# A change to a kernel

A Trainium2 kernel in raw Bass. Each change is traced through the code before it is run; then its result is given, and at the end why.

## The inputs

From the reference program:

~~~python
D_MODEL = 1024
BATCH = 1
SEQ = 1024
DEPTH = 2
GRID_W = 64
CTX_LEN = 256
MLA_HEADS = 8
MLA_NOPE = 64
MLA_ROPE = 32
MLA_V = 64
MLA_QK = MLA_NOPE + MLA_ROPE
MLA_WIDTH = MLA_HEADS * MLA_V
Q_RANK = 256
KV_RANK = 128
SC_WIDTH = 256
SC_K = 3
CF_WIDTH = 256
CF_K = 31
D_MIX = MLA_WIDTH + SC_WIDTH + CF_WIDTH
IN_SPLITS = (Q_RANK, KV_RANK, MLA_ROPE, MLA_WIDTH, SC_WIDTH, SC_WIDTH, SC_WIDTH, SC_WIDTH, 2 * CF_WIDTH, CF_WIDTH)
D_IN = Q_RANK + KV_RANK + MLA_ROPE + MLA_WIDTH + 4 * SC_WIDTH + 3 * CF_WIDTH
ROPE_THETA = 10000.0
Q_BLOCK = 128
EPS = 1e-6
LN_EPS = 1e-5
DEPTH_2 = 1
N_MOD = 6
ADA_SCALE = 0.5
DN_ALPHA = (2 * DEPTH_2) ** 0.25
DN_BETA = (8 * DEPTH_2) ** -0.25
SSD_HEADS = 8
SSD_HEAD_DIM = 64
SSD_INNER = SSD_HEADS * SSD_HEAD_DIM
SSD_GROUPS = 2
SSD_STATE = 128
SSD_CONV = 3
SSD_CHUNK = 128
SSD_XBC = SSD_INNER + 2 * SSD_GROUPS * SSD_STATE
RWKV_HEADS = 4
RWKV_HEAD_DIM = 64
RWKV_WIDTH = RWKV_HEADS * RWKV_HEAD_DIM
RWKV_DECAY_LORA = 64
GLA_HEADS = 4
def setup_inputs(seed=0):
    out = dict(first_inputs(seed))
    for name, value in second_inputs(seed + 1).items():
        if name != "x":
            out[name + "_2"] = value
    return out
def setup_inputs(seed=0):
    import zlib
    import numpy as np
    out = dict(_drawn_inputs(seed))
    spreads = {}
    factors = {'ctx': 3.96,
     'q_norm_w': 8.0,
     'kv_norm_w': 6.849,
     'q_head_norm_w': 8.0,
     'k_head_norm_w': 8.0,
     'cf_conv_b': 5.34,
     'cf_ln_w': 6.617,
     'cf_ln_b': 7.927,
     'cf_pw_b': 4.92,
     'ctx_2': 5.488,
     'c_ctx_2': 6.443,
     'ssd_conv_b_2': 23.3,
     'ssd_dt_bias_2': 81.76,
     'ssd_a_log_2': 2.678,
     'ssd_d_2': 38.528,
     'ssd_norm_w_2': 13.641,
     'rwkv_w2_2': 8.0,
     'rwkv_a0_2': 8.0,
     'rwkv_a2_2': 4.832,
     'rwkv_kk_2': 25.874,
     'rwkv_ka_2': 4.675,
     'rwkv_rk_2': 4.234,
     'rwkv_lnx_w_2': 36.89,
     'rwkv_lnx_b_2': 200.0,
     'gla_gu_2': 5.805,
     'gla_gb_2': 4.408,
     'gla_norm_w_2': 29.616,
     'ln2_b_2': 2.804}
    for name, (base, spread) in spreads.items():
        noise = np.random.default_rng([zlib.crc32(name.encode()), seed]).standard_normal(out[name].shape)
        drawn = base * np.exp(spread * noise) if base else spread * noise
        out[name] = jnp.asarray(drawn.astype(out[name].dtype))
    for name, factor in factors.items():
        out[name] = (out[name] * factor).astype(out[name].dtype)
    return out
~~~

## The kernel

This version passes the check below. Parts that the changes do not touch are left out, as marked.

~~~python
from contextlib import ExitStack, nullcontext
import numpy as np
import concourse.bass as bass
from concourse import mybir
F32 = mybir.dt.float32
U32 = mybir.dt.uint32
I32 = mybir.dt.int32
ALU = mybir.AluOpType
ACT = mybir.ActivationFunctionType
AX = mybir.AxisListType
P = 128
NCTX = 256
NX = 1024
T = NCTX + NX
NT = T // P
D = 1024
KT = D // P
HN = 8
QK = 96
# ... lines 20 to 22 left out
CO = 16
XO = 288
# ... lines 25 to 28 left out
XR, HR, ST, WB, WORK, VEC = 0, 10240, 20480, 24576, 24576, 49200
# ... lines 30 to 34 left out
def host_constants():
    parts, at, n = [], {}, 0
# ... lines 37 to 42 left out
        at[name] = (n, a.shape[1])
# ... lines 44 to 66 left out
    for name, C, scale in (("r", RCH, -np.exp(-0.5)), ("g", GCH, 1.0)):
# ... lines 68 to 71 left out
        lo, hi = r % C < C // 2, r % C >= C // 2
# ... lines 73 to 104 left out
    at, n = {}, 0
    for name, a, l in COLUMNS:
        at[name] = n
# ... lines 108 to 120 left out
    def of(self, *scope):
        return Points(self, scope)
class Points:
    def __init__(self, count, scope):
        self.count, self.scope, self.mine = count, scope, 0
    def hit(self, *name):
        c = self.count
        c.n += 1
        self.mine = c.n
        if name:
            c.known[self.scope + name] = c.n
        return c.sem
    def note(self, *name):
        self.count.known[self.scope + name] = self.mine
    def has(self, *name):
        return self.scope + name in self.count.known
    def at(self, *name):
        c = self.count
        return c.sem, (1 if c.dry else c.known[self.scope + name])
    def own(self):
        return self.count.sem, self.mine or max(self.count.n, 1)
# ... lines 142 to 144 left out
    def turn(self, e):
        i, r = self.n % len(self.sems), self.n // len(self.sems)
        if r:
            e.wait_ge(self.sems[i], 16 * r)
    def hit(self, *name):
        i, r = self.n % len(self.sems), self.n // len(self.sems)
        self.n += 1
        self.known[name] = (i, 16 * (r + 1))
        return self.sems[i]
    def at(self, *name):
        i, v = (0, 16) if self.dry else self.known[name]
        return self.sems[i], v
# ... lines 157 to 173 left out
def weave(*lanes):
    lanes = list(lanes)
# ... lines 176 to 179 left out
def staged(*lanes):
    lanes, t = sorted(lanes, key=lambda x: x[0]), 0
    while lanes:
        for lane in list(lanes):
            if lane[0] <= t and next(lane[1], "end") == "end":
                lanes.remove(lane)
        t += 1
def steps(g):
    for _ in g:
        pass
def paced(g, counts):
    for n in counts:
        for _ in range(n):
            if next(g, "end") == "end":
                return
        yield
def build(nc, A, out):
    with ExitStack() as ctx:
        sem = lambda name: ctx.enter_context(nc.semaphore(name))
        ar = ctx.enter_context(nc.sbuf_tensor("arena", [P, ARENA], F32))
        ps = ctx.enter_context(nc.psum_tensor("banks", [P, 8 * 512], F32))
# ... lines 201 to 208 left out
        B = {n: nc.dram_tensor(n, s, F32).ap() for n, s in shapes.items()}
        B["e_d"] = nc.dram_tensor("e_d", [P, 2], I32).ap()
# ... lines 211 to 214 left out
def program(nc, A, B, out, ar, ps, sems, known, pe, dve, act, pool, sp):
    dry = nc is None
    count = lambda name: Count(sems[name], known.setdefault(name, {}), dry)
    TC, VC, SC, GC = (count(f"{n}_done") for n in ("tensor", "vector", "scalar", "gpsimd"))
    landing = lambda name: Landing(sems[name], known.setdefault(name, {}), dry)
    ld, st = landing("loaded"), landing("stored")
    points = lambda *s: (TC.of(*s), VC.of(*s), SC.of(*s), GC.of(*s))
    gates = 0
    def gate(stores=True):
        nonlocal gates
        gates += 1
        for c in (TC, VC, SC, GC):
            if c.n:
                sp.wait_ge(c.sem, c.n)
        for s, v in ld.landed() + (st.landed() if stores else []):
            sp.wait_ge(s, v)
        sp.sem_inc(sems["stage_open"], 1)
        for e in (pe, dve, act, pool):
            e.wait_ge(sems["stage_open"], gates)
    def reg(o, n, p=P):
        return ar[0:p, o:o + n]
    def bank(b, n=512, p=P):
        return ps[0:p, 512 * b:512 * b + n]
    _, cat = host_constants()
# ... lines 239 to 243 left out
    ident, ones = cm("id"), cm("ones")
# ... lines 245 to 252 left out
    X = reg(XR, 10240).rearrange("p (k t) -> p k t", k=KT)
# ... lines 254 to 326 left out
                    e.tensor_copy(self.row[32 * b:32 * b + 2, :], acc[32 * b:32 * b + 2, :]).then_inc(Vn.hit("row", r), 1)
# ... lines 328 to 351 left out
        def __init__(self, sq, rs, mean, banks, opened=None, per_lane=0):
# ... lines 353 to 365 left out
    class normed:
        def __init__(self, S, src, dst, centre, eps, acol, scol, block, room, there, columns=lambda e: None, quick=False):
# ... lines 368 to 413 left out
        def vector(self, e):
            Tn, Vn, Sn, Gn = points(*self.name())
            n, rs, mean = self.n, self.room.rs[:, 0:self.n], self.room.mean
            for _ in range(2 if self.quick else 9):
                yield
            if self.centre:
                mean = mean[:, 0:n]
# ... lines 421 to 423 left out
                e.tensor_scalar(mean, self.bank[:, 0:n], 1.0 / D, None, ALU.mult).then_inc(Vn.hit("mean"), 1)
                e.wait_ge(*Vn.own())
                for k in range(KT):
                    e.tensor_tensor(self.part(self.dst, k), self.part(self.src, k), mean, ALU.subtract).then_inc(Vn.hit("sub", k), 1)
# ... lines 428 to 432 left out
            e.tensor_scalar(rs, self.bank[:, 0:n], 1.0 / D, self.eps, ALU.mult, ALU.add).then_inc(Vn.hit("var"), 1)
# ... lines 434 to 488 left out
                        self.tiles += [(wi, job, o, 0, w_, ti) for ti in job["tiles"]]
# ... lines 490 to 503 left out
    class project:
        def __init__(self, S, plan, src, norms, after, fine=None):
# ... lines 506 to 510 left out
        def bank(self, n):
            return bank(n % 4 if n < self.fine else n % 2)
# ... lines 513 to 519 left out
        def shape(self, n):
# ... lines 521 to 527 left out
        def staged(self, n):
            p, f = self.shape(n)
            return self.stage[self.plan.place[n] % 8][0:p, 0:f]
# ... lines 531 to 631 left out
    u1, kr_d, y_d = B["u1"], B["kr_d"], B["y_d"]
# ... lines 633 to 873 left out
            e.tensor_reduce(hs, b["sq"].rearrange("p (h n) -> p h n", h=HN), AX.X, ALU.add).then_inc(Vn.hit(), 1)
# ... lines 875 to 903 left out
    class first_into:
        def __init__(self, l, last, mod, there, after, room):
# ... lines 906 to 909 left out
            columns = lambda e: e.wait_ge(*VC.of(mod).at("done", 0))
# ... lines 911 to 950 left out
        def convolutions(self, e):
# ... lines 952 to 954 left out
            lo, hi = (XO, XO + NX) if last else (CO, XO + NX)
# ... lines 956 to 1008 left out
    def first_columns(l):
        m, ac = mod_view(l, 24), reg(ACOL, 16).rearrange("p (k c) -> p k c", c=2)
        nwb = col(f"nw{l}", 0, 8).unsqueeze(2).broadcast_to([P, 8, 2])
        def columns(e, Vn, group):
# ... lines 1013 to 1019 left out
        def __init__(self, S, wdram, blocks, m, ready, opened=None):
# ... lines 1021 to 1059 left out
    class conv_end:
# ... lines 1061 to 1072 left out
        def vector(self, e):
            Tn, Vn, Sn, Gn = points(self.S)
            made = lambda *name: SC.of(self.IN).at("out", self.plan.ends[name])
            lo, hi, z, gc, cbuf = self.lo, self.hi, self.z, self.c_gate, self.cbuf
# ... lines 1077 to 1081 left out
            for si, (t0, n) in enumerate(self.segs):
                mean, rs = self.mean[:, 0:n], self.rs[:, 0:n]
# ... lines 1084 to 1086 left out
                e.tensor_scalar(mean, bank(6)[:, 0:n], 1.0 / 256, None, ALU.mult).then_inc(Vn.hit("mean", si), 1)
                e.wait_ge(*Vn.own())
                for ft in range(2):
                    e.tensor_tensor(z[ft][:, t0:t0 + n], z[ft][:, t0:t0 + n], mean, ALU.subtract).then_inc(Vn.hit("sub", si, ft), 1)
                yield
                e.wait_ge(*Tn.at("sq", si))
                e.tensor_scalar(rs, bank(7)[:, 0:n], 1.0 / 256, 1e-5, ALU.mult, ALU.add).then_inc(Vn.hit("var", si), 1)
# ... lines 1094 to 1103 left out
        def gates(self, e):
            Tn, Vn, Sn, Gn = points(self.S)
            made = lambda *name: SC.of(self.IN).at("out", self.plan.ends[name])
            lo, hi, z, gc = self.lo, self.hi, self.z, self.c_gate
# ... lines 1108 to 1174 left out
    def attention(l, last):
        S = f"att{l}"
        Tn, Vn, Sn, Gn = points(S)
        KTt = reg(WORK, 10240, 96).rearrange("p (h t) -> p h t", h=HN)
        V = reg(WORK + 10240, 5120).rearrange("p (j n) -> p j n", j=NT)
# ... lines 1180 to 1191 left out
        turn = {ti: r for r, ti in enumerate(seq)}
        beside = {} if last else {2: 0, 3: 1}
        pairs = [(t, hp) for ti in range(2, NT) for hp in range(0, HN, 2) for t in ((ti, beside[ti]) if ti in beside else (ti,))]
        items = [(ti, hp + i) for ti, hp in pairs for i in range(2)]
# ... lines 1196 to 1198 left out
        parts = lambda n: [(q, j0, min(4, keys(n) - j0)) for q, j0 in enumerate(range(0, keys(n), 4))]
        value = lambda m: bank(6 + m % 2)
        def before(n, q, step=1):
# ... lines 1202 to 1205 left out
        def core_sync(e):
# ... lines 1207 to 1209 left out
            def queries(r):
                row = QK * seq[r]
# ... lines 1212 to 1216 left out
            def gates(r):
# ... lines 1218 to 1320 left out
                    e.tensor_copy(ptr[n % 4][:, P * j0:P * (j0 + jn)], bank(4)[:, 0:P * jn]).then_inc(Vn.hit("turn", n, 1), 1)
# ... lines 1322 to 1345 left out
        class ended:
# ... lines 1347 to 1354 left out
            def columns(self, e, b):
# ... lines 1356 to 1361 left out
    order = [list(range(NT)), [1, 0] + list(range(NT - 1, 1, -1))]
# ... lines 1363 to 1365 left out
    class Bump:
        def __init__(self, o):
            self.o = o
        def __call__(self, n, p=P):
            r = reg(self.o, n, p)
            self.o += n
            assert self.o <= LIM, (self.o, LIM)
            return r
    class Slots:
# ... lines 1375 to 1380 left out
        def of(self, *use):
            return self.banks[self.uses.index(use) % len(self.banks)]
        def free(self, e, Vn, Sn, *use):
# ... lines 1384 to 1390 left out
    def mixers(after):
        ssd, gla = "ssd", "gla"
        al = Bump(0)
        xs = al(5120).rearrange("p (j n) -> p j n", j=NT)
        bt = al(2560).rearrange("p (j n) -> p j n", j=NT)
        Y = al(4096).rearrange("p (j n) -> p j n", j=8)
# ... lines 1397 to 1401 left out
        before = al.o
# ... lines 1403 to 1409 left out
        al = Bump(before)
        gd, gu, gb_, gtmp = al(1280), al(128), [al(128), al(128)], al(2560)
        al = Bump(CB)
        sets = [dict(acs=al(128), q=al(128), k=al(128), kT=al(128), qx=al(512), kx=al(512), sc=al(512), st=al(256), ds=al(256)) for _ in range(2)]
        assert al.o <= CB + 4 * PW
        al = Bump(CB)
        turned = [al(768) for _ in range(5)]
        assert al.o <= CB + 4 * PW
        al = Bump(CB + 8 * PW)
        GY = al(2048).rearrange("p (j n) -> p j n", j=8)
        gla_ = al(2560)
        ssd_w, gla_w, S = al(512), al(256), al(48)
# ... lines 1422 to 1424 left out
        items = [(step, d) for step in range(NT) for d in range(2)]
# ... lines 1426 to 1434 left out
        def hb(a, d, ti, full=True):
# ... lines 1436 to 1500 left out
                e.tensor_tensor(lav[:, d, :, :], ps[:, 2560:3840].rearrange("p (j n) -> p j n", j=NT), gb_[d].unsqueeze(1).broadcast_to([P, NT, P]), ALU.add).then_inc(Vn.hit("gate", d), 1)
# ... lines 1502 to 1580 left out
                e.tensor_tensor(h8(Y[:, ti - 2, :]), h8(xs[:, ti, :]), dsk.unsqueeze(2).broadcast_to([P, 8, 64]), ALU.mult).then_inc(Gn.hit("Y", ti), 1)
# ... lines 1582 to 1616 left out
                        e.tensor_tensor(Y[:, ti - 2, :], Y[:, ti - 2, :], yo, ALU.add).then_inc(Vn.hit("Y", ti, d), 1)
# ... lines 1618 to 1714 left out
                e.tensor_scalar(at(b["st"], cs[0]), GSd, GS[:, go + 4 + cs[0]:go + 5 + cs[0]], None, ALU.mult).then_inc(Vn.hit(), 1)
# ... lines 1716 to 1718 left out
                    e.scalar_tensor_tensor(dst, at(b["st"], c), GG[:, 40 * d + 4 * ti + c:40 * d + 4 * ti + c + 1], at(b["ds"], c), ALU.mult, ALU.add).then_inc(Vn.hit("state"), 1)
# ... lines 1720 to 1754 left out
        class inside:
# ... lines 1756 to 1817 left out
            def scalar(self, e):
                r, ti = self.r, self.ti
                Tn, Vn, Sn, Gn = points("inside", r)
                def wide(u):
# ... lines 1822 to 1861 left out
        def squares_scalar(e, r):
            Tn, Vn, Sn, Gn = points("ends")
            e.wait_ge(*Gn.at("z", r))
            for g in range(2):
                e.activation(end_of[r % 2]["t"][:, 256 * g:256 * g + 256], Y[:, inner[r] - 2, 256 * g:256 * g + 256], ACT.Square, scale=0.5, accum_out=S[:, 6 * r + g:6 * r + g + 1]).then_inc(Sn.hit("square", r), 1)
            yield
        def sums_vector(e, r):
            Tn, Vn, Sn, Gn = points("ends")
            e.wait_ge(*Gn.at("square", r))
            e.tensor_reduce(S[:, 6 * r + 2:6 * r + 6], h4(end_of[r % 2]["q"]), AX.X, ALU.add).then_inc(Vn.hit("sum", r), 1)
            yield
        groups = [(0, 6), (6, 8)]
        def roots_scalar(e, i):
            Tn, Vn, Sn, Gn = points("ends")
            a, b = groups[i]
            e.wait_ge(*Vn.at("var", i))
            e.activation(S[:, 6 * a:6 * b], S[:, 6 * a:6 * b], ACT.Sqrt).then_inc(Sn.hit("root", i), 1)
            yield
        def ends_vector(e):
            Tn, Vn, Sn, Gn = points("ends")
            def variances(i):
# ... lines 1883 to 1886 left out
                e.tensor_scalar(S[:, 6 * a:6 * b], S[:, 6 * a:6 * b], 1.0 / 64, 1e-5, ALU.mult, ALU.add).then_inc(Vn.hit("var", i), 1)
            def inverse(i):
                a, b = groups[i]
                e.wait_ge(*Sn.at("root", i))
                e.reciprocal(S[:, 6 * a:6 * b], S[:, 6 * a:6 * b]).then_inc(Vn.hit("rs", i), 1)
# ... lines 1892 to 1924 left out
        def ends_scalar(e):
            Tn, Vn, Sn, Gn = points("ends")
            for r in range(8):
# ... lines 1928 to 1930 left out
                e.activation(turned[r][:, 0:512], bank(r % 2), ACT.Copy).then_inc(Sn.hit("ssd", r), 1)
                e.wait_ge(*Tn.at("gla", r))
                e.activation(turned[r][:, 512:768], bank(4 + r % 2)[:, 0:256], ACT.Copy).then_inc(Sn.hit("gla", r), 1)
                Sn.note("out", r)
        def store_turned(e, S, r, row0, nk, buf):
            e.wait_ge(*SC.of("ends").at(S, r))
# ... lines 1937 to 1956 left out
        sp.wait_ge(*VC.of("inside", 7).at("sum"))
# ... lines 1958 to 1961 left out
        gate(stores=False)
    def rwkv():
        al = Bump(0)
        RK = al(10240).rearrange("p (j n) -> p j n", j=NT)
        R, K, V, KK = (RK[:, :, 256 * i:256 * i + 256] for i in range(4))
        Y = al(2048).rearrange("p (j n) -> p j n", j=8)
        lo_ = [al(1280) for _ in range(3)]
        BS = al(80)
        rows = al(256 * 9)
        rb = [rows[:, 256 * i:256 * i + 256] for i in range(9)]
        w2, a2, g2 = al(256), al(256), al(256)
        mark = al.o
        mix = "rwkv"
        heads = lambda a: a.rearrange("p (g n) -> p g n", n=64)
        met = []
        for ti in (ti for step in zip(*order) for ti in step):
            if ti not in met:
                met.append(ti)
        def scan_sync(e):
            def load(dst, src, *name):
                ld.turn(e)
                e.dma_start(dst, src).then_inc(ld.hit(mix, *name), 16)
            srcs = [A["rwkv_w0_2"][0, 0], A["rwkv_a0_2"][0, 0], A["rwkv_w0_2"][0, 1], A["rwkv_a0_2"][0, 1], None, A["rwkv_ka_2"][0],
                    A["rwkv_rk_2"][0].rearrange("a b -> (a b)"), A["rwkv_lnx_w_2"][0], A["rwkv_lnx_b_2"][0]]
            parameter = lambda i: row_bcast(e, rb[i], srcs[i], mix, "row", i)
            tile = lambda ti: load(RK[:, ti, :], B["rk_d"][P * ti:P * ti + P, :], "tile", ti)
            assert all(RK.shape[2] * (ti + 1) <= 7680 for ti in met[0:3])
            for i, (nm, dst) in enumerate((("w2", w2), ("a2", a2))):
                load(lo_[i], B["lo_d"][P * i:P * i + P, :], "lo", i)
# ... lines 1991 to 1996 left out
            load(lo_[2], B["lo_d"][256:384, :], "lo", 2)
            load(g2, A["rwkv_g2_2"][0], "g2")
            parameter(7), parameter(8)
        loads = scan_sync(sp)
        next(loads)
        yield
        def there(e, n, *parameters):
            for i in parameters if n < 2 else ():
                e.wait_ge(*ld.at(mix, "row", i))
            step, d = items[n]
            if next(i for i, (s_, f) in enumerate(items) if order[f][s_] == order[d][step]) == n:
                e.wait_ge(*ld.at(mix, "tile", order[d][step]))
        al.o = mark
        z3 = lambda a: a.rearrange("p (g v) -> p g v", g=2)
        h64 = lambda a: a.rearrange("p (h n) -> p h n", n=64)
        both4 = lambda nm: cm(nm).unsqueeze(1).broadcast_to([P, 4, 64])
        LEVELS = (2, 4, 8, 16, 32)
        PERIOD, LONG = 7, 18
        half = [slice(0, 64), slice(64, 128)]
        items = [(step, d) for step in range(NT) for d in range(2)]
# ... lines 2017 to 2022 stand in the diff
                self.tr = al(1024)
                self.aT, self.bT, self.kT, self.rT = (self.tr[:, 256 * j:256 * j + 256].rearrange("p (g t) -> p g t", g=2) for j in range(4))
                self.AB, self.BQ = al(512), al(768)
                self.AN = self.AB[:, 256:512]
                self.BT, self.QK_, self.QB = (self.BQ[:, 256 * j:256 * j + 256] for j in range(3))
                self.TTN, self.XX = al(512), al(256)
                self.TT_, self.TN = self.TTN[:, 0:256], self.TTN[:, 256:512]
                self.am = [al(256), al(256)]
                self.WT, self.X1, self.UB, self.q1 = (al(256) for _ in range(4))
                self.WTv = z3(self.WT)
                self.gs, self.step = al(6), al(2)
                self.gsv = self.gs.rearrange("p (g c) -> p g c", g=2)
                self.sl = Slots([bank(2 * i), bank(2 * i + 1)])
                for n in range(i, len(items), 3):
                    give = self.sl.give
                    give("lo", n), give("cum", n), give("tr", n, 0), give("tr", n, 1)
# ... lines 2039 to 2044 left out
                    give("wt", n, 0), give("wt", n, 1)
        lanes = [lane(i) for i in range(3)]
        def grams(b, want):
            return [((b.bT, b.aT), (b.aT, b.bT)), ((b.kT, b.aT), (b.kT, b.rT), (b.bT, b.rT)) if want else ((b.kT, b.aT),)]
        def pre_tensor(e, n):
            Tn, Vn, Sn, Gn = points("rwkv_scan")
            step, d = items[n]
            b, f, hp, ti, want = lanes[n % 3], d == 0, half[d], order[d][step], wanted(step, d)
            sl, tok, v = b.sl, slice(P * ti, P * ti + P), V[:, ti, :]
            o = sl.of("lo", n)
            sl.free(e, Vn, Sn, "lo", n)
            if n == 0:
                for name in (("lo", 0), ("lo", 1), ("w2",), ("a2",)):
                    e.wait_ge(*ld.at(mix, *name))
            op = e.matmul(o[:, 0:256], lo_[0][hp, tok], w2[hp, :], start=True, stop=True)
            op = e.matmul(o[:, 256:512], lo_[1][hp, tok], a2[hp, :], start=True, stop=True)
            op.then_inc(Tn.hit("lo", n), 1)
# ... lines 2062 to 2064 left out
            sl.free(e, Vn, Sn, "cum", n)
# ... lines 2066 to 2081 left out
            for gi, grp in enumerate(grams(b, want)):
                e.wait_ge(*Sn.at("free", "tr", n, gi))
# ... lines 2084 to 2093 left out
            for li, s_ in enumerate(LEVELS):
# ... lines 2095 to 2107 left out
                e.wait_ge(*Sn.at("free", "x", n, s_))
# ... lines 2109 to 2114 left out
                if s_ == 2:
# ... lines 2116 to 2118 left out
                    e.wait_ge(*Vn.at("free", "gram", n, 1, 1))
# ... lines 2120 to 2132 left out
            op.then_inc(Tn.hit("wt", n), 1)
            e.wait_ge(*Sn.at("free", "x1", n))
# ... lines 2135 to 2140 left out
        def pre_vector(e, n):
# ... lines 2142 to 2146 left out
            e.wait_ge(*Tn.at("lo", n))
            if n >= 3 and wanted(*items[n - 3]):
                e.wait_ge(*Gn.at("q1", n - 3))
            e.tensor_tensor(b.la2, sl.of("lo", n), rows[:, 512 * d:512 * d + 512], ALU.add).then_inc(Vn.hit("free", "lo", n), 1)
# ... lines 2151 to 2153 left out
            e.scalar_tensor_tensor(b.kd, b.aa, 1.0, rb[5], ALU.subtract, ALU.mult).then_inc(Vn.hit(), 1)
# ... lines 2155 to 2158 left out
            e.scalar_tensor_tensor(b.acs, b.sg, float(np.exp(-0.5)), sl.of("cum", n)[:, 0:256], ALU.mult, ALU.add).then_inc(Vn.hit("free", "cum", n), 1)
            if n >= 2:
                e.tensor_tensor(b.step.unsqueeze(2), lanes[(n - 2) % 3].gsv[:, :, 0:1], b.gsv[:, :, 1:2], ALU.mult).then_inc(Vn.hit("step", n), 1)
            yield
            if n >= 3:
                e.wait_ge(*Vn.at("chain_end", n - 3))
# ... lines 2165 to 2171 left out
            if want:
                e.wait_ge(*Gn.at("q1", n))
                e.tensor_reduce(BS[:, 40 * d + 4 * ti:40 * d + 4 * ti + 4], h4(b.q1), AX.X, ALU.add).then_inc(Vn.hit("bonus", n), 1)
            yield
            for gi, grp in enumerate(grams(b, want)):
# ... lines 2177 to 2182 left out
                for pa in range(2):
                    e.tensor_tensor(dst[:, pa], sl.of("gram", n, gi, pa)[:, 0:P * w_].rearrange("p (q g n) -> p q g n", q=w_, g=2), msk, ALU.mult).then_inc(Vn.hit("free", "gram", n, gi, pa), 1)
# ... lines 2185 to 2200 left out
        def pre_scalar(e, n):
# ... lines 2202 to 2216 left out
            e.wait_ge(*Vn.at("free", "cum", n))
# ... lines 2218 to 2220 left out
            if n >= 3:
                e.wait_ge(*Tn.at("end", n - 3))
            for q in range(2):
                w_ = 512 if want or q == 0 else 256
                e.wait_ge(*Tn.at("tr", n, q))
                e.activation(b.tr[:, 512 * q:512 * q + w_], sl.of("tr", n, q)[:, 0:w_], ACT.Copy).then_inc(Sn.hit("free", "tr", n, q), 1)
# ... lines 2227 to 2229 left out
            for li, s_ in enumerate(LEVELS):
                e.wait_ge(*Tn.at("x", n, li))
                e.activation(b.XX, sl.of("x", n, s_)[:, 0:256], ACT.Copy).then_inc(Sn.hit("free", "x", n, s_), 1)
                yield
                if s_ == 2:
                    e.wait_ge(*Tn.at("x1", n))
                    e.activation(b.X1, sl.of("x1", n)[:, 0:256], ACT.Copy).then_inc(Sn.hit("free", "x1", n), 1)
                yield
            e.wait_ge(*Tn.at("ub", n))
            for c, tp in enumerate(half):
                e.activation(b.WTv[:, :, tp], sl.of("wt", n, c)[:, 0:P].rearrange("p (g t) -> p g t", g=2), ACT.Copy, scale=-1.0).then_inc(Sn.hit("turned", n, c), 1)
            for c, tp in enumerate(half):
                e.activation(b.UB[tp, :], sl.of("wt", n, c)[tp, 256:512], ACT.Copy, scale=-1.0).then_inc(Sn.hit("free", "wt", n, c), 1)
            yield
        def pre_gpsimd(e, n):
            Tn, Vn, Sn, Gn = points("rwkv_scan")
            step, d = items[n]
            b, f, ti, want = lanes[n % 3], d == 0, order[d][step], wanted(step, d)
            def masked(li):
                if li >= 2:
                    e.wait_ge(*Tn.at("x", n, li - 2))
                e.tensor_tensor(h64(b.am[li % 2]), h64(b.AN), both4(("lvl" if f else "lvu") + str(LEVELS[li])), ALU.mult).then_inc(Gn.hit("am", n, li), 1)
            yield
            yield
            there(e, n, 6)
            e.wait_ge(*Vn.at("kd", n))
            if want:
                if n >= 3 and wanted(*items[n - 3]):
                    e.wait_ge(*Vn.at("bonus", n - 3))
                e.tensor_tensor(b.q1, R[:, ti, :], b.kd, ALU.mult).then_inc(Gn.hit(), 1)
                e.wait_ge(*Gn.own())
                e.tensor_tensor(b.q1, b.q1, rb[6], ALU.mult).then_inc(Gn.hit("q1", n), 1)
            yield
            yield
            yield
            e.wait_ge(*Vn.at("free", "gram", n, 0, 1))
            masked(0)
            yield
            masked(1)
            yield
            for li, s_ in enumerate(LEVELS):
                yield
                if li < 3:
                    masked(li + 2)
                yield
            yield
# ... lines 2276 to 2285 left out
        def chain_tensor(e, n):
            Tn, Vn, Sn, Gn = points("rwkv_scan")
            step, d = items[n]
            b, s, ti, want = lanes[n % 3], chains[d], order[d][step], wanted(step, d)
            v, o = V[:, ti, :], s.bank
            yield
            for ci, c in enumerate(s.chunks):
                tp = half[c]
                e.wait_ge(*Sn.at("turned", n, 1))
                if n >= 2:
                    e.wait_ge(*Vn.at("chain_end", n - 2))
                e.wait_ge(*(Vn.at("zt", n, ci) if n >= 2 or ci else Vn.at("cleared")))
                for g in range(2):
                    op = e.matmul(o[tp, P * g:P * g + P], b.WTv[:, g, tp], z3(s.zt[step % 2][ci])[:, g, :], start=True, stop=True)
                op.then_inc(Tn.hit("u", n, ci), 1)
                yield
                e.wait_ge(*Vn.at("u", n, ci))
                if not last_chunk(step, ci):
                    for g in range(2):
                        for first, (lhs, rhs) in enumerate(((b.ka, v), (b.be, s.U))):
                            for pa in range(2):
                                h = 2 * g + pa
                                hs_ = slice(64 * h, 64 * h + 64)
                                op = e.matmul(o[half[pa], 256 + 64 * g:320 + 64 * g], lhs[tp, hs_], rhs[tp, hs_], start=not first, stop=bool(first))
                    op.then_inc(Tn.hit("dz", n, ci), 1)
                yield
            if want:
                e.wait_ge(*Vn.at("scaled", n))
                e.wait_ge(*Vn.at("read", n))
                for g in range(2):
                    for cj, c in enumerate(s.chunks):
                        op = e.matmul(o[half[c], P * g:P * g + P], b.rT[:, g, half[c]], z3(s.zt[step % 2][cj])[:, g, :], start=True, stop=False)
                    for h in (2 * g, 2 * g + 1):
                        hs_ = slice(64 * h, 64 * h + 64)
                        for lhs, rhs in ((b.QK_, v), (b.QB, s.U)):
                            for tp in half:
                                op = e.matmul(o[tp, hs_], lhs[tp, hs_], rhs[tp, hs_], start=False, stop=lhs is b.QB and h % 2 == 1)
                op.then_inc(Tn.hit("end", n), 1)
            else:
                Tn.note("end", n)
            yield
        def chain_vector(e, n):
            Tn, Vn, Sn, Gn = points("rwkv_scan")
            step, d = items[n]
            b, s, ti, want = lanes[n % 3], chains[d], order[d][step], wanted(step, d)
            there = 2 * order[1 - d].index(ti) + 1 - d
            zt = s.zt[step % 2]
            yield
            for ci, c in enumerate(s.chunks):
                tp = half[c]
                e.wait_ge(*Tn.at("u", n, ci))
                e.wait_ge(*Sn.at("free", "wt", n, 1))
                e.tensor_tensor(s.U[tp, :], s.bank[tp, 0:256], b.UB[tp, :], ALU.add).then_inc(Vn.hit("u", n, ci), 1)
                yield
                if not last_chunk(step, ci):
                    e.wait_ge(*Tn.at("dz", n, ci))
                    for pa in range(2):
                        pr_ = half[pa]
                        e.tensor_tensor(z3(s.Z)[pr_, :, pr_], z3(zt[ci])[pr_, :, pr_], s.bank[pr_, 256:384].rearrange("p (g v) -> p g v", g=2), ALU.add).then_inc(Vn.hit(), 1)
                    Vn.note("read", n)
                    into, by = (s.zt[1 - step % 2][0], lanes[(n + 2) % 3].step.unsqueeze(2)) if ci else (zt[1], b.gsv[:, :, 2:3])
                    e.wait_ge(*Vn.own())
                    if ci:
                        e.wait_ge(*Vn.at("step", n + 2))
                        e.tensor_tensor(z3(into), z3(s.Z), by.broadcast_to([P, 2, P]), ALU.mult).then_inc(Vn.hit("zt", n + 2, 0), 1)
                    else:
                        e.wait_ge(*Sn.at("gs", n))
                        e.tensor_tensor(z3(into), z3(s.Z), by.broadcast_to([P, 2, P]), ALU.mult).then_inc(Vn.hit("zt", n, 1), 1)
                        Vn.note("scaled", n)
                    Vn.note("chain_end", n)
                yield
            if want:
                e.wait_ge(*Tn.at("end", n))
                if there < n:
                    e.wait_ge(*Vn.at("chain_end", there))
                e.tensor_tensor(Y[:, ti - 2, :], Y[:, ti - 2, :], s.bank[:, 0:256], ALU.add).then_inc(Vn.hit("chain_end", n), 1)
            yield
        def stages(pre, then=None):
            lanes_ = [(PERIOD * n, pre(n)) for n in range(len(items))]
            return lanes_ + [(PERIOD * n + LONG, then(n)) for n in range(len(items))] if then else lanes_
        def clear(e):
            Tn, Vn, Sn, Gn = points("rwkv_scan")
            for s in chains:
                e.memset(s.zeros, 0.0).then_inc(Vn.hit(), 1)
# ... lines 2370 to 2456 stand in the diff
    ROOMS = LIM - 6144
    SCORED = (38, 38, 60, 61)
    def moe_sparse(m2):
        H2, X2 = H[:, :, NCTX:T], X[:, :, NCTX:T]
        NS, NE, SLOTS = sum(CAPS) // 4, 50, 6
        NB, NR = NS + NE, NX + 4 * P
        h_d, l_d, e_d = B["h_d"], B["l_d"], B["e_d"]
        r_d = [B["r_d"], B["r1_d"]]
        weights = reg(0, 6144 * SLOTS).rearrange("p (s n) -> p s n", s=SLOTS)
        al = Bump(6144 * SLOTS)
        LB, L32, L64, L96 = (al(2 * n).rearrange("p (b c) -> p b c", c=2) for n in (NB, NS, NS, NS))
        lists = {0: LB, 32: L32, 64: L64, 96: L96}
        er, nt = al(2 * P), al(1)
        g2r = al(1024)
        mark = al.o
        al = Bump(20480)
# ... lines 2473 to 2479 left out
        assert al.o <= WB
        al = Bump(WB)
        SC_, SELS, MR, MK, CW, DST = (al(512) for _ in range(6))
# ... lines 2483 to 2494 left out
        both = ps[:, 512:1536]
        assert al.o <= CB
        shw = reg(CB, 4096).rearrange("p (k n) -> p k n", k=KT)
        sh = Bump(mark)
        shw2 = sh(2048).rearrange("p (f n) -> p f n", f=2)
        assert sh.o <= ROOMS
        ssg, shd, shT = ([sh(256), sh(256)] for _ in range(3))
        sog = [sh(1024), sh(1024)]
        stg, xst = [sh(1024), sh(1024)], [sh(1024), sh(1024)]
        assert sh.o <= LIM
        ABK2, HBK, OBK = [bank(3), bank(7)], bank(4), ps[:, 2560:3584]
# ... lines 2506 to 2523 left out
        def early_vector(e):
# ... lines 2525 to 2530 left out
            e.tensor_copy(g2r, both).then_inc(Vn.hit("row"), 1)
# ... lines 2532 to 2545 left out
        def early_gpsimd(e, loaded):
# ... lines 2547 to 2552 left out
            for name, rows in (("zh", h_d[NX:NR, :]), ("zr", r_d[0][NX:NR, :]), ("zr1", r_d[1])):
                st.turn(e)
                e.dma_start(rows.rearrange("(a p) n -> p a n", p=P), zt.unsqueeze(1).broadcast_to([P, rows.shape[0] // P, D])).then_inc(st.hit("route", name), 16)
# ... lines 2556 to 2563 left out
        def route_sync(e):
            Tn, Vn, Sn, Gn = points("route")
            for q in range(9):
                if q < 8:
                    e.wait_ge(*SC.of("shared").at("turned", turn_at["H", q]))
                    ld.turn(e)
                    e.dma_start(h_d[P * q:P * q + P, :], stg[q % 2]).then_inc(ld.hit("route", "h", q), 16)
                if q:
                    e.wait_ge(*VC.of("shared").at("sum", q - 1))
# ... lines 2573 to 2579 left out
            for row, rows, n in ((0, P, NB), (32, 96, NS), (64, 64, NS), (96, 32, NS)):
                ld.turn(e)
                e.dma_start(lists[row][0:rows], l_d.rearrange("(p b) c -> p b c", p=P)[row:row + rows, 0:n, :]).then_inc(ld.hit("route", "list", row), 16)
        def route_tensor(e):
# ... lines 2584 to 2593 left out
            op.then_inc(Tn.hit("order"), 1)
# ... lines 2595 to 2846 left out
        al = Bump(mark)
# ... lines 2848 to 2855 left out
        class blocks:
            def __init__(self, S, q0, turns, word, counts, ld, st):
# ... lines 2858 to 2863 left out
                for q in range(q0, self.q1):
                    own = whose[4 * (q - q0):4 * (q - q0) + 4]
                    n = max(m for m in (1, 2, 4) if all(len(set(own[c:c + m])) == 1 for c in range(0, 4, m)))
                    parts = [(own[c], slice(32 * c, 32 * (c + n))) for c in range(0, 4, n)]
# ... lines 2868 to 3064 left out
        def end_tensor(e):
            Tn, Vn, Sn, Gn = points("end")
            for i in summed:
                both_there(e, i)
                for n in range(2):
                    c = slice(512 * n, 512 * n + 512)
                    op = e.matmul(base[i][:, c], ident, rr[i][:, c], start=True, stop=False)
                    op = e.matmul(base[i][:, c], ident, r1[i][:, c], start=False, stop=True)
                op.then_inc(Tn.hit("both", i), 1)
        def end_vector(e):
            Tn, Vn, Sn, Gn = points("end")
            e.memset(eps, 1e-5).then_inc(Vn.hit("eps"), 1)
            def added(i):
                both_there(e, i)
                e.tensor_tensor(rr[i], rr[i], r1[i], ALU.add).then_inc(Vn.hit("both", i), 1)
            def last(i):
                if i == turns_[0]:
                    e.wait_ge(*ld.at("end", "w"))
                    e.wait_ge(*ld.at("end", "b"))
                e.wait_ge(*Sn.at("root", i))
                e.reciprocal(sd[:, i:i + 1], sd[:, i:i + 1]).then_inc(Vn.hit(), 1)
                e.scalar_tensor_tensor(r1[i], base[i], less[:, i:i + 1], w2r, ALU.add, ALU.mult).then_inc(Vn.hit(), 1)
                e.wait_ge(*Vn.own())
                e.scalar_tensor_tensor(r1[i], r1[i], sd[:, i:i + 1], b2r, ALU.mult, ALU.add).then_inc(Vn.hit("done", i), 1)
            added(0), added(2)
            for n, i in enumerate(turns_):
                last(i)
                for j in turns_[n + 2:n + 3]:
                    if j not in summed:
                        added(j)
        def end_scalar(e):
            Tn, Vn, Sn, Gn = points("end")
            for n, i in enumerate(turns_):
                e.wait_ge(*(Tn if i in summed else Vn).at("both", i))
                if n == 0:
                    e.wait_ge(*Vn.at("eps"))
                e.activation(junk[0], base[i], ACT.Identity, accum_out=less[:, i:i + 1]).then_inc(Sn.hit(), 1)
                e.wait_ge(*Sn.own())
                e.activation(less[:, i:i + 1], less[:, i:i + 1], ACT.Identity, scale=-1.0 / D).then_inc(Sn.hit(), 1)
                e.wait_ge(*Sn.own())
                e.activation(junk[1], base[i], ACT.Square, bias=less[:, i:i + 1], accum_out=sd[:, i:i + 1]).then_inc(Sn.hit(), 1)
                e.wait_ge(*Sn.own())
                e.activation(sd[:, i:i + 1], sd[:, i:i + 1], ACT.Sqrt, scale=1.0 / D, bias=eps).then_inc(Sn.hit("root", i), 1)
# ... lines 3108 to 3144 left out
        for g, at, of in ((0, 0, 8), (2, 8, 32)):
# ... lines 3146 to 3148 left out
    class mixing:
# ... lines 3150 to 3175 left out
        def vector(self, e):
# ... lines 3177 to 3185 left out
            e.tensor_tensor(cc_[:, 9:18], cc_[:, 9:18], mu(3), ALU.subtract).then_inc(Vn.hit("own"), 1)
            def mix(n):
# ... lines 3188 to 3200 left out
                e.scalar_tensor_tensor(o[:, NCTX:T - GRIDW], grid[:, GRIDW:NX], mc[3], o[:, NCTX:T - GRIDW], ALU.mult, ALU.add).then_inc(Vn.hit("mix", n), 1)
            heads = lambda a: a.rearrange("p (g n) -> p g n", n=64)
# ... lines 3203 to 3309 left out
    def second_to_third(ended):
# ... lines 3311 to 3315 left out
        columns = lambda e: e.wait_ge(*VC.of("mod2").at("done", 0))
# ... lines 3317 to 3347 left out
        def convolve(e):
            Tn, Vn, Sn, Gn = points("in2")
            cw, lo, hi = cols["xcw"], CO, XO + NX
# ... lines 3351 to 3363 left out
        def activated(e):
            Tn, Vn, Sn, Gn = points("in2")
            lo, hi = CO, XO + NX
# ... lines 3367 to 3382 left out
    def third_out(early_sync, early_tensor, early_vector, early_gpsimd, scores, shared_products):
# ... lines 3384 to 3414 left out
        lanes = lambda f: [(1 + 8 * i, f(ln[i])) for i in range(4)] + [(14 + 8 * i, f(n3[i])) for i in range(4)]
# ... lines 3416 to 3461 left out
~~~

## The check

Each version is built for the chip and then run in the instruction-level simulator with its race detector on. The run must end, and the outputs must be finite and agree with the reference within bounds. A version can fail by a data race, a semaphore race, a deadlock, NaN or inf, wrong values, a read of memory that it has not written, or a refusal by the build. The simulator fills memory that was never written with NaN and refuses most reads of bytes that still belong to an earlier tile.

## Change 1, to the kernel above

~~~diff
--- before.py
+++ after.py
@@ -2017,6 +2017,7 @@
         wanted = lambda step, d: order[d][step] >= 2
         class lane:
             def __init__(self, i):
+                self.at = al.o
                 self.la2, self.kd, self.bb, self.acs, self.ep, self.em, self.ex = (al(n) for n in (512, 256, 256, 256, 256, 256, 256))
                 self.sg, self.aa = self.la2[:, 0:256], self.la2[:, 256:512]
                 self.al_, self.be, self.ka, self.rh = (al(256) for _ in range(4))
@@ -2370,87 +2371,131 @@
             e.memset(BS, 0.0).then_inc(Vn.hit(), 1)
             e.memset(Y, 0.0).then_inc(Vn.hit("cleared"), 1)
             e.wait_ge(*Vn.own())
+        end = "rwkv_end"
+        parts = [slice(4, 8, 1), slice(3, 9, 5), slice(2, 10, 7)]
+        wide = [len(range(c.start, c.stop, c.step)) for c in parts]
+        own_y = lambda i: Y[:, parts[i].start - 2:parts[i].stop - 2:parts[i].step, :].rearrange("p j (h n) -> p j h n", n=64)
+        spent = Bump(lanes[2].at)
+        t1, t2, sq = ([spent(256 * w) for w in wide] for _ in range(3))
+        mean, root = ([spent(4 * w) for w in wide] for _ in range(2))
+        assert spent.o <= lanes[2].at + 7680
+        gates = [ps[:, 2048:3072], bank(4), bank(2)]
+        columns = [ps[:, 0:1024], bank(5), bank(3)]
+        ybuf = sq
+        j4 = lambda a: a.rearrange("p (j h n) -> p j h n", h=4, n=64)
+        each = lambda a: a.rearrange("p (j h) -> p j h", h=4).unsqueeze(3)
+        rows_of = lambda a, i: a.unsqueeze(1).broadcast_to([P, wide[i], 256])
+        by_tile = lambda a: a.rearrange("p (j n) -> p j n", n=256)
+        tiles = lambda i: range(parts[i].start, parts[i].stop, parts[i].step)
+        scan_of = lambda c: c.of("rwkv_scan")
+        last_of = lambda ti: max(n for n, (step, d) in enumerate(items) if order[d][step] == ti)
+        def end_vector(e, i):
+            Tn, Vn, Sn, Gn = points(end)
+            w = wide[i]
+            shape = [P, w, 4, 64]
+            for ti in tiles(i):
+                e.wait_ge(*scan_of(VC).at("chain_end", last_of(ti)))
+            if i == 0:
+                e.wait_ge(*scan_of(VC).at("chain_end", 17))
+                e.wait_ge(*scan_of(TC).at("end", 17))
+                e.wait_ge(*scan_of(VC).at("bonus", 18))
+                e.wait_ge(*scan_of(VC).at("bonus", 19))
+                e.tensor_tensor(BS[:, 0:40], BS[:, 0:40], BS[:, 40:80], ALU.add).then_inc(Vn.hit("bonus"), 1)
+            e.tensor_reduce(mean[i].rearrange("p (j h) -> p j h", h=4), own_y(i), AX.X, ALU.add).then_inc(Vn.hit(), 1)
+            yield
+            e.wait_ge(*Vn.own())
+            e.tensor_scalar(mean[i], mean[i], 1.0 / 64, None, ALU.mult).then_inc(Vn.hit(), 1)
+            e.wait_ge(*Vn.own())
+            e.tensor_tensor(j4(t1[i]), own_y(i), each(mean[i]).broadcast_to(shape), ALU.subtract).then_inc(Vn.hit("sub", i), 1)
+            yield
+            e.wait_ge(*Sn.at("sq", i))
+            e.tensor_reduce(root[i].rearrange("p (j h) -> p j h", h=4), j4(sq[i]), AX.X, ALU.add).then_inc(Vn.hit(), 1)
+            e.wait_ge(*Vn.own())
+            e.tensor_scalar(root[i], root[i], 1.0 / 64, 64e-5, ALU.mult, ALU.add).then_inc(Vn.hit("var", i), 1)
+            yield
+            e.wait_ge(*Sn.at("root", i))
+            e.reciprocal(root[i], root[i]).then_inc(Vn.hit(), 1)
+            e.wait_ge(*Vn.own())
+            e.tensor_tensor(j4(t1[i]), j4(t1[i]), each(root[i]).broadcast_to(shape), ALU.mult).then_inc(Vn.hit(), 1)
+            yield
+            if i == 0:
+                e.wait_ge(*ld.at(mix, "row", 7))
+            e.wait_ge(*Vn.own())
+            e.tensor_tensor(by_tile(t1[i]), by_tile(t1[i]), rows_of(rb[7], i), ALU.mult).then_inc(Vn.hit(), 1)
+            yield
+            e.wait_ge(*Gn.at("bonus", i))
+            e.wait_ge(*Vn.own())
+            e.tensor_tensor(t1[i], t1[i], t2[i], ALU.add).then_inc(Vn.hit(), 1)
+            yield
+            e.wait_ge(*Tn.at("gate", i))
+            e.wait_ge(*Vn.own())
+            e.tensor_tensor(t1[i], t1[i], gates[i], ALU.mult).then_inc(Vn.hit("y", i), 1)
+            yield
+        def end_scalar(e, i):
+            Tn, Vn, Sn, Gn = points(end)
+            e.wait_ge(*Vn.at("sub", i))
+            e.activation(sq[i], t1[i], ACT.Square).then_inc(Sn.hit("sq", i), 1)
+            yield
+            e.wait_ge(*Vn.at("var", i))
+            e.activation(root[i], root[i], ACT.Sqrt).then_inc(Sn.hit("root", i), 1)
+            yield
+        def out_scalar(e, i):
+            Tn, Vn, Sn, Gn = points(end)
+            for k in range(2 if i == 0 else 1):
+                e.wait_ge(*Tn.at("out", i, k if i == 0 else 1))
+                e.activation(ybuf[i][:, 512 * k:512 * k + 512], columns[i][:, 512 * k:512 * k + 512], ACT.Copy).then_inc(Sn.hit("out", i, k), 1)
+            Sn.note("out", i, 1)
+            yield
+        def gate_tensor(e, i):
+            Tn, Vn, Sn, Gn = points(end)
+            if i == 0:
+                e.wait_ge(*ld.at(mix, "lo", 2))
+                e.wait_ge(*ld.at(mix, "g2"))
+            if i == 1:
+                e.wait_ge(*Vn.at("y", 0))
+            else:
+                e.wait_ge(*scan_of(SC).at("free", "wt", 17 if i == 0 else 19, 1))
+            for j, ti in enumerate(tiles(i)):
+                op = e.matmul(gates[i][:, 256 * j:256 * j + 256], lo_[2][:, P * ti:P * ti + P], g2, start=True, stop=True)
+            op.then_inc(Tn.hit("gate", i), 1)
+            yield
+        def out_tensor(e, i):
+            Tn, Vn, Sn, Gn = points(end)
+            if i == 0:
+                e.wait_ge(*scan_of(SC).at("free", "wt", 18, 1))
+            e.wait_ge(*Vn.at("y", i))
+            for k in range(2):
+                for j in range(wide[i]):
+                    op = e.transpose(columns[i][:, 128 * wide[i] * k + P * j:128 * wide[i] * k + P * j + P], t1[i][:, 256 * j + P * k:256 * j + P * k + P], ident)
+                op.then_inc(Tn.hit("out", i, k), 1)
+            yield
+        def bonus_gpsimd(e, i):
+            Tn, Vn, Sn, Gn = points(end)
+            if i == 0:
+                e.wait_ge(*Vn.at("bonus"))
+                e.wait_ge(*ld.at(mix, "row", 8))
+            bonus = BS[:, 0:40].rearrange("p (j h) -> p j h", h=4)[:, parts[i], :]
+            e.tensor_tensor(j4(t2[i]), V[:, parts[i], :].rearrange("p j (h n) -> p j h n", n=64), bonus.unsqueeze(3).broadcast_to([P, wide[i], 4, 64]), ALU.mult).then_inc(Gn.hit(), 1)
+            e.wait_ge(*Gn.own())
+            e.tensor_tensor(by_tile(t2[i]), by_tile(t2[i]), rows_of(rb[8], i), ALU.add).then_inc(Gn.hit("bonus", i), 1)
+            yield
+        def out_gpsimd(e, i):
+            c = 128 * wide[i]
+            for k in range(2):
+                e.wait_ge(*SC.of(end).at("out", i, k))
+                for j, run in enumerate([tiles(i)] if parts[i].step == 1 else [[ti] for ti in tiles(i)]):
+                    n, t0 = P * len(run), P * run[0] - NCTX
+                    st.turn(e)
+                    e.dma_start(y_d[512 + P * k:640 + P * k, NCTX + t0:NCTX + t0 + n], ybuf[i][:, c * k + n * j:c * k + n * j + n]).then_inc(st.hit(end, "y", i, k, j), 16)
+            yield
         steps(loads)
         clear(dve)
-        staged(*stages(lambda n: pre_tensor(pe, n), lambda n: chain_tensor(pe, n)))
-        staged(*stages(lambda n: pre_vector(dve, n), lambda n: chain_vector(dve, n)))
-        staged(*stages(lambda n: pre_scalar(act, n)))
-        staged(*stages(lambda n: pre_gpsimd(pool, n)))
-        gate()
-        al.o = mark
-        t1, t2, sq = ([al(1024), al(1024)] for _ in range(3))
-        ybuf = [al(1024), al(1024)]
-        mean, root = [al(16), al(16)], [al(16), al(16)]
-        gates = [ps[:, 0:1024], ps[:, 1024:2048]]
-        columns = [ps[:, 2048:3072], ps[:, 3072:4096]]
-        flat = lambda a: a.rearrange("p j n -> p (j n)")
-        each = lambda a: a.unsqueeze(2).broadcast_to([P, 16, 64])
-        row4 = lambda a: a.unsqueeze(1).broadcast_to([P, 4, 256])
-        by4 = lambda a: a.rearrange("p (j n) -> p j n", j=4)
-        end = "rwkv_end"
-        def end_vector(e):
-            Tn, Vn, Sn, Gn = points(end)
-            e.tensor_tensor(BS[:, 0:40], BS[:, 0:40], BS[:, 40:80], ALU.add).then_inc(Vn.hit(), 1)
-            for i in range(2):
-                y = heads(flat(Y[:, 4 * i:4 * i + 4, :]))
-                e.tensor_reduce(mean[i], y, AX.X, ALU.add).then_inc(Vn.hit(), 1)
-                e.wait_ge(*Vn.own())
-                e.tensor_scalar(mean[i], mean[i], 1.0 / 64, None, ALU.mult).then_inc(Vn.hit(), 1)
-                e.wait_ge(*Vn.own())
-                e.tensor_tensor(heads(t1[i]), y, each(mean[i]), ALU.subtract).then_inc(Vn.hit("sub", i), 1)
-            for i in range(2):
-                v, bonus = V[:, 4 * i + 2:4 * i + 6, :].rearrange("p j (h n) -> p j h n", n=64), BS[:, 16 * i + 8:16 * i + 24].rearrange("p (j h) -> p j h", j=4)
-                e.wait_ge(*Sn.at("sq", i))
-                e.tensor_reduce(root[i], heads(sq[i]), AX.X, ALU.add).then_inc(Vn.hit(), 1)
-                e.wait_ge(*Vn.own())
-                e.tensor_scalar(root[i], root[i], 1.0 / 64, 64e-5, ALU.mult, ALU.add).then_inc(Vn.hit("var", i), 1)
-                e.tensor_tensor(t2[i].rearrange("p (j h n) -> p j h n", j=4, n=64), v, bonus.unsqueeze(3).broadcast_to([P, 4, 4, 64]), ALU.mult).then_inc(Vn.hit(), 1)
-                e.wait_ge(*Vn.own())
-                e.tensor_tensor(by4(t2[i]), by4(t2[i]), row4(rb[8]), ALU.add).then_inc(Vn.hit(), 1)
-                e.wait_ge(*Sn.at("root", i))
-                e.reciprocal(root[i], root[i]).then_inc(Vn.hit(), 1)
-                e.wait_ge(*Vn.own())
-                e.tensor_tensor(heads(t1[i]), heads(t1[i]), each(root[i]), ALU.mult).then_inc(Vn.hit(), 1)
-                e.wait_ge(*Vn.own())
-                e.tensor_tensor(by4(t1[i]), by4(t1[i]), row4(rb[7]), ALU.mult).then_inc(Vn.hit(), 1)
-                e.wait_ge(*Vn.own())
-                e.tensor_tensor(t1[i], t1[i], t2[i], ALU.add).then_inc(Vn.hit(), 1)
-                e.wait_ge(*Tn.at("gate", i))
-                e.wait_ge(*Vn.own())
-                e.tensor_tensor(t1[i], t1[i], gates[i], ALU.mult).then_inc(Vn.hit("y", i), 1)
-        def end_scalar(e):
-            Tn, Vn, Sn, Gn = points(end)
-            for i in range(2):
-                e.wait_ge(*Vn.at("sub", i))
-                e.activation(sq[i], t1[i], ACT.Square).then_inc(Sn.hit("sq", i), 1)
-            for i in range(2):
-                e.wait_ge(*Vn.at("var", i))
-                e.activation(root[i], root[i], ACT.Sqrt).then_inc(Sn.hit("root", i), 1)
-            for i in range(2):
-                for k in range(2):
-                    e.wait_ge(*Tn.at("out", i, k))
-                    e.activation(ybuf[i][:, 512 * k:512 * k + 512], columns[i][:, 512 * k:512 * k + 512], ACT.Copy).then_inc(Sn.hit("out", i, k), 1)
-        def end_tensor(e):
-            Tn, Vn, Sn, Gn = points(end)
-            for i in range(2):
-                for j in range(4):
-                    ti = 4 * i + j + 2
-                    op = e.matmul(gates[i][:, 256 * j:256 * j + 256], lo_[2][:, P * ti:P * ti + P], g2, start=True, stop=True)
-                op.then_inc(Tn.hit("gate", i), 1)
-            for i in range(2):
-                e.wait_ge(*Vn.at("y", i))
-                for k in range(2):
-                    for j in range(4):
-                        op = e.transpose(columns[i][:, 512 * k + P * j:512 * k + P * j + P], t1[i][:, 256 * j + P * k:256 * j + P * k + P], ident)
-                    op.then_inc(Tn.hit("out", i, k), 1)
-        def end_gpsimd(e):
-            Sn = SC.of(end)
-            for i in range(2):
-                for k in range(2):
-                    e.wait_ge(*Sn.at("out", i, k))
-                    st.turn(e)
-                    e.dma_start(y_d[512 + P * k:640 + P * k, 512 * i + NCTX:512 * i + NCTX + 512], ybuf[i][:, 512 * k:512 * k + 512]).then_inc(st.hit(end, "y", i, k), 16)
-        end_vector(dve), end_scalar(act), end_tensor(pe), end_gpsimd(pool)
+        staged(*stages(lambda n: pre_tensor(pe, n), lambda n: chain_tensor(pe, n)),
+               (147, gate_tensor(pe, 0)), (157, out_tensor(pe, 0)), (157, gate_tensor(pe, 1)), (158, gate_tensor(pe, 2)), (160, out_tensor(pe, 1)), (170, out_tensor(pe, 2)))
+        staged(*stages(lambda n: pre_vector(dve, n), lambda n: chain_vector(dve, n)),
+               (145, paced(end_vector(dve, 0), (1, 1, 1, 1, 1, 0, 0, 1, 1))), (150, end_vector(dve, 1)), (158, end_vector(dve, 2)))
+        staged(*stages(lambda n: pre_scalar(act, n)), (147, end_scalar(act, 0)), (152, end_scalar(act, 1)), (157, out_scalar(act, 0)), (158, end_scalar(act, 2)), (161, out_scalar(act, 1)), (171, out_scalar(act, 2)))
+        staged(*stages(lambda n: pre_gpsimd(pool, n)), *[(153, bonus_gpsimd(pool, i)) for i in range(3)], *[(160 + i, out_gpsimd(pool, i)) for i in range(3)])
         gate()
     ALPHA = 2.0 ** 0.25
     XB = TB3[1:]
~~~

### Trace

1. Hunk by hunk.
 - Hunk 1: `self.at = al.o` records each lane's arena start.
 - Hunk 2, removed: a full `gate()`, then the end stage in fresh room after `mark`, with banks 0-3 as gates and 4-7 as columns.
 - Hunk 2, added: three parts of tiles (4-7; 3,8; 2,9); scratch `spent` inside lane 2; gates in banks 4-5, 4, 2; columns in banks 0-1, 5, 3.
 - Hunk 2, added: generators for the four engines, staged among the scan at t=145 to 171. The bonus product moves to Pool. Stores grow from four to ten.

2. Tile times. `order` gives the forward chain ti=step at n=2·ti, and the backward chain ti=11-step from step 2, so n=23-2·ti. `last_of` then gives 4:15, 5:13, 6:12, 7:14, 3:17, 8:16, 2:19, 9:18. The slices give [4,5,6,7], [3,8], [2,9], and `own_y` shifts each by 2, giving Y rows 2-5, 1 and 6, 0 and 7. Each part waits `chain_end` for its own tiles. `chain_end` is noted mid-chain and hit again at the Y add, so a wait emitted between could take the early value. The Y add is emitted at t=7n+23: 15 at 128, 17 at 142, 18 at 149, 19 at 156. The waits are emitted at 145, 150 and 158, each after the final hit of its items.

3. Scratch size. Lane 2 holds la2 0-512, six 256s to 2048, al_/be/ka/rh to 3072, tr to 4096, AB to 4608, BQ to 5376, TTN to 5888, XX to 6144, am to 6656, WT/X1/UB/q1 to 7680, then gs and step. `spent` takes t1 2048, t2 2048, sq 2048, mean 32, root 32: 6208 words, within `lanes[2].at + 7680`. Does a later item still read lane 2? Item 19 computes `step` from `lanes[(n - 2) % 3].gsv`, lane 17%3=2, but gs sits at 7680, above the scratch. Lane 2 serves n=2,5,...,17 and never again.

4. Is lane 2 dead when first overwritten? The first scratch write is the reduce into `mean[0]`, which lies in am[0]. Before it DVE waits `chain_end` 17 and `scan_of(TC).at("end", 17)`. PE matmuls complete in program order, so that count covers PE's reads of am, tr, be, ka, QK_ and QB. ACT's writes to tr and XX, and Pool's to am, feed PE before it. Pool's `masked` reads of AN produce the am that PE consumed. Pool's kd read precedes `q1`, on which DVE's bonus waits. ACT's first scratch write waits `sub`, and Pool's waits `Vn.at("bonus")`, both hit after those waits. ACT's operand preparation for item 17 is partly left out; the printed dependencies lead into the chain.

5. BS. `bonus` 18 and 19 are waited before the sum, and the DVE count covers earlier ones. Could item 19's bonus be emitted after the wait at 145, stopping DVE on itself? Pool's `masked(0)`, its sixth segment, waits gram 0, which follows the bonus in `pre_vector`. Item 19 starts at 133, which puts the bonus near 137.

6. PSUM. Lane i owns banks 2i and 2i+1; the last two uses, `wt` 0 and 1, occupy both.
 - Gates 0, banks 4-5: PE waits `free wt 17 1`, hit after ACT has read both halves.
 - Columns 0, banks 0-1: waits `free wt 18 1`; 18 is lane 0's last item.
 - Gates 1, bank 4: waits `y 0`, after DVE read banks 4-5.
 - Columns 1, bank 5: waits `y 1`, which is later than `y 0`.
 - Gates 2, bank 2: waits `free wt 19 1`. Columns 2, bank 3: PE issues it at 170, behind that same wait.
 
 For part 0, ACT reads bank 0 while PE writes bank 1. For parts 1 and 2 both k share one bank, and ACT waits `out i 1`, so no PE write overlaps its read. By the PSUM page of the Trainium skill any two engines on one bank and quadrant collide; each bank here has one user at a time. Nothing accumulates across the regions: every matmul starts its own group.

7. DVE hazards, part 0. Reduce, own, scale, own, subtract; `sq` from ACT; reduce, own, scale; `root` from ACT; reciprocal, own, multiply; own, rb[7]; own and Gn bonus, add; own and Tn gate, multiply. `Points.mine` is per generator, so `own` names its own last hit despite interleaving. The Vector page warns that a same-engine read-after-write is not safe by itself; each such pair here has a wait. Rows 7 and 8 are waited by their reading engines at i=0. Pool's V tiles were waited in `there(e, n, 6)`, which Pool calls for all items.

8. Deadlock, first slot. `paced` counts total seven, matching seven segments: 145 reduce, 146 sub, 147 sq, 148 root, 149 row, 152 bonus, 153 gate. DVE at 147 waits for ACT's Square at 147, behind `pre_scalar(19)` up to that time. On DVE, lanes sort by start, so `pre_vector(19)` at 133 and chain 18 at 144 come before the end stage. The exact steps of the left-out level lines are not visible; nothing printed makes ACT need a later DVE step. Pool's bonus at 153 needs only DVE's 145; its last `masked` is segment 12, t=145. PE's gate 0 at 147 needs ACT's item 17.

9. Deadlock, the tight slot. `end_vector(1)` starts at 150, ahead of chain 19 at 151. At 156 DVE waits `gate 1`, emitted by PE only at 157, behind `out_tensor(0)` and chain 19's `end`. Does that `end` need the DVE work now blocked? It waits `u` (152, 154), `scaled` and `read` (153). The second chunk is the last and writes no Z. All are issued before 156, and `y 0` was hit at 153. Only DVE's Y add of 19 stands behind the wait, and PE does not need it before gate 1. The chain closes. DVE's wait for `sq 1` at 152 does precede chain 19's first U, but ACT's Square needs `sub 1` from 151, with chain 18 finished at 149.

10. Later slots. ACT at 157 waits PE's `out 0`, then at 158 `sub 2` from DVE 159; DVE there needs only gate 1 from PE 157. PE 160 needs `y 1` (156), and 170 needs `y 2` (164), which needs gate 2 (158), bonus 2 and `root 2` (ACT 159). Pool's stores start at 160, after all bonuses. No cycle appears.

11. Output indexing. Part 0: columns at 512k+128j, one run, y_d columns 512-1023. Part 1: 256k+128j, tiles 3 and 8 at 384 and 1024. Part 2: tiles 2 and 9 at 256 and 1152. Copies are 512 wide, one for parts 1 and 2; `Sn.note("out", i, 1)` gives the second name the same count. `ybuf = sq` is rewritten only after `y i`, later than DVE's reduce of sq. Ten stores use `st.turn`, and the closing `gate()` waits for all to land.

12. Operand rules. Pool touches only SBUF, DVE takes one PSUM input per instruction, starts are partition 0, and patterns have at most three free dims, as in `[P, w, 4, 64]`. Pool's second op rereads t2 on the same partitions behind `Gn.own()`.

13. Weighing. No fault was found. The riskiest access is the scratch over lane 2 while items 18 and 19 run; `e.wait_ge(*scan_of(TC).at("end", 17))` with the 7680 assertion closes it. The residual risk is a cross-queue cycle through the left-out level steps. The forecast is a pass.

Verdict before the run: it passes the check (chance of passing: 87 in 100).

### Result

The version passed the check. It also gave the right result on a Trainium2 chip.

## Why change 1 passed

A near version failed with a data race:

~~~text
PsumBankConflict: PSUM bank conflict (core 0): Activation READ(banks) and the earlier PE WRITE(banks) both use PSUM bank 5, partitions 0-31, and nothing orders them: the earlier instruction is PE instruction #11794 and engine Activation is only synchronized with PE instructions through #11792.
Prior Instruction I-26395 :  PE Matmult out=[dt.float32@banks_set+2944:[[4096, 128], [1, 128]]] in=[dt.float32@arena_set+49506:[[52900, 128], [1, 128]], dt.float32@arena_set+36064:[[52900, 128], [1, 128]]] start_tensor_calc=True stop_tensor_calc=True is_transpose=True tile_size=(128, 128) tile_position=(0, 0)  update:S[tensor_done]++1
[cut]
~~~

From that version to this one:

~~~diff
--- before.py
+++ after.py
@@ -2442,8 +2442,8 @@
         def out_scalar(e, i):
             Tn, Vn, Sn, Gn = points(end)
-            c = 128 * wide[i]
-            for k in range(2):
-                e.wait_ge(*Tn.at("out", i, k))
-                e.activation(ybuf[i][:, c * k:c * k + c], columns[i][:, c * k:c * k + c], ACT.Copy).then_inc(Sn.hit("out", i, k), 1)
+            for k in range(2 if i == 0 else 1):
+                e.wait_ge(*Tn.at("out", i, k if i == 0 else 1))
+                e.activation(ybuf[i][:, 512 * k:512 * k + 512], columns[i][:, 512 * k:512 * k + 512], ACT.Copy).then_inc(Sn.hit("out", i, k), 1)
+            Sn.note("out", i, 1)
             yield
         def gate_tensor(e, i):
~~~

The place most easily broken is PSUM bank 5. `columns = [ps[:, 0:1024], bank(5), bank(3)]` gives part 0 a bank per `k`, but parts 1 and 2 are two tiles wide, so `128 * wide[i] * k` puts both values of `k` in one bank.

`out_scalar` keeps it right: for `i > 0` the loop runs once, waits `Tn.at("out", i, k if i == 0 else 1)`, the count of the last transposes, and copies all 512 columns. `Sn.note("out", i, 1)` then gives the stores their second name. For part 0, reading bank 0 while PE writes bank 1 is safe.

The near version waited `Tn.at("out", i, k)` and read half a bank at a time. The message puts the PE write at `banks_set+2944`: 2944 - 2560 = 384 columns into bank 5, which is part 1, `k` = 1, second tile. Activation was synchronized only through #11792; #11794 is two instructions later, consistent with the two transposes of `k` = 1. So the Activation read is likely the `k` = 0 copy.

The deciding rule, in the message and in the PSUM page of the Trainium skill: two engines may not use one bank and quadrant at once, even at disjoint columns. The page calls it a hardware error; the near version on a chip is not run.

The trace in hindsight. Step 6 decided it: "both k share one bank, and ACT waits `out i 1`" is exactly the line that the near version lacked. The riskiest access named in step 13 was the lane 2 scratch; the near version failed elsewhere, at a place already closed in step 6.

Step 5's "near 137" rests on left-out lines of `pre_vector`; Pool's wait on gram 0 does not fix where DVE's queue holds the bonus. Steps 4 and 8 also lean on left-out lines and say so. The pass settles these for the simulator: no self-wait on `bonus` 19, no cycle through the level steps, no race on lane 2. The right result on the chip is a separate observation of that run.

To carry over. When a change packs several tensor-engine outputs into one PSUM bank, check that something orders the read against every write into that bank and quadrant (the reading engine waits for the last of them, or PE waits for the read before it writes there again), not only against the write of the columns it reads.
